# A change to a kernel

A Trainium2 kernel in Tile. Each change is traced through the code before it is run; then its result is given, and at the end why.

## The inputs

From the reference program:

~~~python
D_MODEL = 1024
BATCH = 1
SEQ = 2048
DEPTH = 1
DEC_BATCH = 1
DEC_SEQ = 32
PAST_LEN = 256
CHUNK = 64
BAND_CHUNKS = 8
A_WINDOW = BAND_CHUNKS * CHUNK
N_HEADS_A = 8
HEAD_DIM_A = 64
WIDTH_A = N_HEADS_A * HEAD_DIM_A
REL_CLIP = 256
N_HEADS_B = 4
KEY_DIM_B = 64
VAL_DIM_B = 128
WIDTH_BK = N_HEADS_B * KEY_DIM_B
WIDTH_BV = N_HEADS_B * VAL_DIM_B
GATE_RANK = 16
GATE_TAU = 16.0
GLA_BLOCK = 16
N_MEM = 256
N_HEADS_MEM = 4
HEAD_DIM_MEM = D_MODEL // N_HEADS_MEM
D_FF = -(-(8 * D_MODEL) // (3 * 256)) * 256
MIX_WIDTH = WIDTH_A + WIDTH_BV
IN_SIZES = (WIDTH_A, WIDTH_A, WIDTH_A, WIDTH_BK, WIDTH_BK, WIDTH_BV, GATE_RANK, WIDTH_BV)
IN_OFFSETS = tuple(int(v) for v in np.cumsum(IN_SIZES)[:-1])
IN_WIDTH = sum(IN_SIZES)
EPS = 1e-6
kernel_name = "hybrid_chunkband_gla_stream_step"
_drawn_inputs = setup_inputs
def setup_inputs(seed: int = 0) -> dict:
    key = jax.random.key(seed)
    ks = iter(jax.random.split(key, 40))
    nrm = lambda shape, scale: jax.random.normal(next(ks), shape, jnp.float32) * scale
    gain = lambda shape: 1.0 + nrm(shape, 0.05)
    a_keep = min(A_WINDOW, PAST_LEN)
    L = DEPTH
    return {
        "x_prompt": nrm((BATCH, SEQ, D_MODEL), 1.0),
        "x_sample": nrm((DEC_BATCH, DEC_SEQ, D_MODEL), 1.0),
        "mem_prompt": nrm((BATCH, N_MEM, D_MODEL), 1.0),
        "cache_a_k": nrm((L, DEC_BATCH, a_keep, N_HEADS_A, HEAD_DIM_A), 1.0),
        "cache_a_v": nrm((L, DEC_BATCH, a_keep, N_HEADS_A, HEAD_DIM_A), 1.0),
        "state_gla": nrm((L, DEC_BATCH, N_HEADS_B, KEY_DIM_B, VAL_DIM_B), 1.0),
        "cache_mem_k": nrm((L, DEC_BATCH, N_MEM, N_HEADS_MEM, HEAD_DIM_MEM), 1.0),
        "cache_mem_v": nrm((L, DEC_BATCH, N_MEM, N_HEADS_MEM, HEAD_DIM_MEM), 1.0),
        "g_pre_mix": gain((L, D_MODEL)),
        "w_in": nrm((L, D_MODEL, IN_WIDTH), D_MODEL ** -0.5),
        "rel_bias": nrm((L, N_HEADS_A, 2 * REL_CLIP + 1), 0.2),
        "w_alpha2": nrm((L, GATE_RANK, WIDTH_BK), GATE_RANK ** -0.5),
        "b_alpha": nrm((L, WIDTH_BK), 0.1),
        "g_gla_out": gain((L, WIDTH_BV)),
        "w_o": nrm((L, MIX_WIDTH, D_MODEL), MIX_WIDTH ** -0.5),
        "g_post_mix": gain((L, D_MODEL)),
        "g_pre_mem": gain((L, D_MODEL)),
        "g_mem": gain((L, D_MODEL)),
        "w_mq": nrm((L, D_MODEL, D_MODEL), D_MODEL ** -0.5),
        "w_mk": nrm((L, D_MODEL, D_MODEL), D_MODEL ** -0.5),
        "w_mv": nrm((L, D_MODEL, D_MODEL), D_MODEL ** -0.5),
        "w_mo": nrm((L, D_MODEL, D_MODEL), D_MODEL ** -0.5),
        "g_post_mem": gain((L, D_MODEL)),
        "g_pre_ffn": gain((L, D_MODEL)),
        "w_ffn_gate": nrm((L, D_MODEL, D_FF), D_MODEL ** -0.5),
        "w_ffn_up": nrm((L, D_MODEL, D_FF), D_MODEL ** -0.5),
        "w_ffn_down": nrm((L, D_FF, D_MODEL), D_FF ** -0.5),
        "g_post_ffn": gain((L, D_MODEL)),
    }
def setup_inputs(seed=0):
    import zlib
    import numpy as np
    out = dict(_drawn_inputs(seed))
    spreads = {}
    factors = {}
    for name, (base, spread) in spreads.items():
        noise = np.random.default_rng([zlib.crc32(name.encode()), seed]).standard_normal(out[name].shape)
        drawn = base * np.exp(spread * noise) if base else spread * noise
        out[name] = __import__('jax').numpy.asarray(drawn.astype(out[name].dtype))
    for name, factor in factors.items():
        out[name] = (out[name] * factor).astype(out[name].dtype)
    return out
~~~

## The kernel

This version passes the check below. Parts that the changes do not touch are left out, as marked.

~~~python
from contextlib import ExitStack
from functools import partial
import concourse.bass as bass
import concourse.tile as tile
from concourse import mybir
from concourse._compat import with_exitstack
F32 = mybir.dt.float32
F32R = mybir.dt.float32r
AF = mybir.ActivationFunctionType
ALU = mybir.AluOpType
AX = mybir.AxisListType
PSUM = bass.MemoryType.PSUM
DRAM = bass.MemoryType.DRAM
P = 128
D = 1024
KT = D // P
TP = 2048
TS = 32
T = TP + TS
HA = 8
HB = 4
NMEM = 256
DFF = 2816
NF = DFF // P
# ... lines 25 to 38 left out
def encoder_step(ctx, tc, ins, outs):
    nc = tc.nc
    PE, ACT, DVE, POOL, SP = nc.tensor, nc.scalar, nc.vector, nc.gpsimd, nc.sync
    ACT.preload_act_table_set("natural_log_exp_and_others")
    cpool = ctx.enter_context(tc.tile_pool(name="cpool", bufs=1))
    wph = ctx.enter_context(ExitStack())
    wp = wph.enter_context(tc.tile_pool(name="wpool", bufs=4))
    dpool = ctx.enter_context(tc.tile_pool(name="dpool", bufs=1, space=DRAM))
    RW = dict(reuse_waits="tile")
    PRI = 4000
    QLEAD = 0.5
    ident = cpool.tile([P, P], F32, name="ident")
    with tc.high_priority(offset=2 * PRI):
        SP.dma_start(ident, ins["c_ident"])
    ones = cpool.tile([P, P], F32, name="ones")
    DVE.memset(ones, 1.0)
    eps_t = cpool.tile([P, 1], F32, name="eps_t")
    DVE.memset(eps_t, EPS)
    gains = {}
# ... lines 58 to 60 left out
        gains[gname] = gt
    flip = [0]
    lo_set = [[nc.gpsimd, nc.vector, nc.gpsimd]]
    def split(hi, lo, src, lo_eng=None):
        ACT.copy(hi, src)
        if lo_eng is None:
            flip[0] += 1
            lo_eng = lo_set[0][flip[0] % len(lo_set[0])]
        lo_eng.tensor_tensor(out=lo, in0=src, in1=hi.bitcast(F32), op=ALU.subtract)
    def rstd_of(pool, ps_ap, n, count, name, bufs=2):
        r = pool.tile([P, n], F32, tag="rstd", name=name, bufs=bufs)
        ACT.activation(r, ps_ap, AF.Ln, bias=eps_t, scale=1.0 / count)
        ACT.activation(r, r, AF.Exp, scale=-0.5)
        return r
    def norm_fm(pool, pspool, xs, n, name, tag="dense", rbufs=2):
        acc = pool.tile([P, n], F32, tag="nacc", name=name + "_acc")
# ... lines 77 to 80 left out
                sq = pool.tile([P, n], F32, tag="nsq", name=f"{name}_sq{k}")
                ACT.activation(sq, xs[k], AF.Square)
                (POOL if k % 2 else DVE).tensor_tensor(out=acc, in0=acc, in1=sq, op=ALU.add)
        ps = pspool.tile([P, 512], F32, tag=tag, name=name + "_ps")
# ... lines 85 to 92 left out
    def w_piece(wp, src, name, lo_eng=None):
        kk, m = src.shape[1], src.shape[2]
        with tc.high_priority(offset=PRI):
            raw = wp.tile([P, 544], F32, tag="wraw", name=name + "_r")[:, : kk * m].rearrange("p (k m) -> p k m", k=kk)
            SP.dma_start(raw, src)
            w = wp.tile([P, 2, 544], F32R, tag="wsp", name=name + "_s")
# ... lines 99 to 102 left out
    def load_w(wp, src, c0, width, name, lo_eng=None):
        kk = 544 // max(width, 128)
        res = []
        for k0 in range(0, KT, kk):
# ... lines 107 to 110 left out
    def mm3(ps, parts, first=True, last=True, skip=False):
        seq = []
        for (lh, ll), (rh, rl) in parts:
            seq += [(lh, rh), (lh, rl), (ll, rh)]
        for i, (a, b) in enumerate(seq):
            PE.matmul(ps, lhsT=a, rhs=b, start=first and i == 0, stop=last and i == len(seq) - 1, skip_group_check=skip)
    def weave(*lists, lead=1.0):
        todo = [((i + 0.5) / len(items) * (1.0 if li else lead), li, i, it) for li, items in enumerate(lists) for i, it in enumerate(items)]
        return [it for *_, it in sorted(todo, key=lambda x: x[:3])]
    BLK = [(0, 512), (512, 512), (1024, 512), (1536, 544)]
    NB = len(BLK)
# ... lines 122 to 136 left out
    CB = [(i * 416, 416) for i in range(5)]
    h2d = [dpool.tile([D, n], F32, name=f"h2d{b}") for b, (_, n) in enumerate(CB)]
    x2d = [dpool.tile([D, n], F32, name=f"x2d{b}") for b, (_, n) in enumerate(CB)]
# ... lines 140 to 142 left out
    def pieces(blocks, t0, t1):
        res = []
        for b, (s, n) in enumerate(blocks):
            lo, hi = max(t0, s), min(t1, s + n)
            if lo < hi:
                res.append((b, lo - s, hi - s, lo - t0))
        return res
    win = ins["w_in"][0]
    with ExitStack() as ph:
        lp = ph.enter_context(tc.tile_pool(name="al", bufs=2))
        kp = ph.enter_context(tc.tile_pool(name="ac", bufs=1))
        up = ph.enter_context(tc.tile_pool(name="au", bufs=3))
        gp = ph.enter_context(tc.tile_pool(name="ag", bufs=1))
        mp = ph.enter_context(tc.tile_pool(name="am", bufs=10))
        sp = ph.enter_context(tc.tile_pool(name="as", bufs=2))
        xp = ph.enter_context(tc.tile_pool(name="ax", bufs=5))
        pb = ph.enter_context(tc.tile_pool(name="apb", bufs=2, space=PSUM))
        pq = ph.enter_context(tc.tile_pool(name="apq", bufs=1, space=PSUM))
        po_ = ph.enter_context(tc.tile_pool(name="apo", bufs=1, space=PSUM))
        pd = ph.enter_context(tc.tile_pool(name="apd", bufs=2, space=PSUM))
        pm = ph.enter_context(tc.tile_pool(name="apm", bufs=2, space=PSUM))
        def xtile(name):
            return xp.tile([P, 1088], F32, tag="xw", name=name)
        def norm_tile(src, tn, g, x_dst, h_dst, name, t_in=None, t_out=None, dst=None):
# ... lines 167 to 199 left out
            mv = [mp.tile([P, 2, 544], F32R, tag="mov", name=f"mv0_{k}") for k in range(KT)]
# ... lines 201 to 220 left out
        def load_mov(src, n, name, order=range(KT)):
# ... lines 222 to 225 left out
                m_ = mp.tile([P, 2, 544], F32R, tag="mov", name=f"{name}_{k}")
# ... lines 227 to 243 left out
                    ps = pd.tile([P, 512], F32, tag="dense", name=f"{name}_ps{ci}")
# ... lines 245 to 256 left out
                    pst = pd.tile([P, 512], F32, tag="dense", name=f"kst{cc}_{j}")
# ... lines 258 to 270 left out
                    ps = pd.tile([P, 512], F32, tag="dense", name=f"{name}_ps{ti}")
# ... lines 272 to 276 left out
                        pst = pd.tile([P, 512], F32, tag="dense", name=f"{name}_lps{ti}")
# ... lines 278 to 424 left out
                        ptp = pq.tile([P, 4, P], F32, tag="pt", name=f"pt{t}_{h}_{j0}")
# ... lines 426 to 442 left out
            pst = pq.tile([P, 4, P], F32, tag="pt", name=f"kcp_{c}")
# ... lines 444 to 460 left out
                ptp = pq.tile([P, 4, P], F32, tag="pt", name=f"spt_{h}")
# ... lines 462 to 500 left out
            sg = gp.tile([P, 512], F32, tag="sg", name=name + "_sg")
# ... lines 502 to 592 left out
        def attn(b):
# ... lines 594 to 602 left out
            order = (0, 4, 1, 2, 3) if b == NB - 1 else (0, 1, 2, 3)
# ... lines 604 to 607 left out
            items = [partial(gates, order[0])]
# ... lines 609 to 619 left out
        def out_proj(b):
            s, n = BLK[b]
            chunks = even_split(n, 512)
            mv, y, ys, accs = {}, [], [], []
            order = (4, 5, 6, 7, 0, 1, 2, 3)
            def first():
# ... lines 626 to 629 left out
            def square(k, name):
                if k == 0:
                    ACT.activation(accs[0][:, 0], ys[0], AF.Square)
                else:
                    sq = sp.tile([P, 544], F32, tag="st", name=f"{name}_{b}_{k}")[:, :n]
                    ACT.activation(sq, ys[k], AF.Square)
                    DVE.tensor_tensor(out=accs[0][:, 0], in0=accs[0][:, 0], in1=sq, op=ALU.add)
            def rstd(name):
                acc, c0 = accs[0], 0
# ... lines 639 to 644 left out
            def tile_m(m):
                w = load_w(wp, ins["w_o"][0], m * P, P, f"wo{b}_{m}")
                c0 = 0
                for ci, cn in enumerate(chunks):
                    ps = pd.tile([P, 512], F32, tag="dense", name=f"wops{b}_{m}_{ci}")
# ... lines 650 to 653 left out
            def resid(j):
                acc = accs[0]
                for k in (2 * j, 2 * j + 1):
                    xr = sp.tile([P, 544], F32, tag="hr", name=f"x0r{b}_{k}")[:, :n]
# ... lines 658 to 662 left out
            def scale(j):
                acc = accs[0]
                for k in (2 * j, 2 * j + 1):
                    DVE.scalar_tensor_tensor(out=ys[k], in0=ys[k], scalar=gains["g_pre_mem"][:, k : k + 1], in1=acc[:, 1], op0=ALU.mult, op1=ALU.mult)
                    SP.dma_start(h1d[b][k * P : (k + 1) * P, :], ys[k])
            fin = [partial(rstd, "sqa")] + [partial(resid, j) for j in range(4)] + [partial(rstd, "sqb")] + [partial(scale, j) for j in range(4)]
            return [first], [partial(tile_m, m) for m in range(KT)], fin
        def mem_kv():
            mv = []
            def first(tag):
                mv.clear()
                for k2 in range(KT // 2):
                    m_ = mp.tile([P, 2, 544], F32R, tag="mov", name=f"mm{tag}_{k2}")
                    for j in range(2):
                        raw = sp.tile([P, 544], F32, tag="hr", name=f"mm{tag}_r{k2}_{j}")[:, :NMEM]
# ... lines 678 to 681 left out
            def key(m):
                w = load_w(wp, ins["w_mk"][0], m * P, P, f"wmk{m}")
                ps = pd.tile([P, 512], F32, tag="dense", name=f"mkps{m}")
# ... lines 685 to 688 left out
                for j in range(2):
                    pst = pd.tile([P, 512], F32, tag="dense", name=f"mkt{m}_{j}")
# ... lines 691 to 697 left out
                    ps = pd.tile([P, 512], F32, tag="dense", name=f"mvps{g4}_{tt}")
# ... lines 699 to 704 left out
        def mem_q0():
            n = CB[0][1]
            mv = {}
            def first():
# ... lines 709 to 711 left out
                ps = pd.tile([P, 512], F32, tag="dense", name=f"mqps0_{m}")
# ... lines 713 to 726 left out
        for b in range(NB):
# ... lines 728 to 733 left out
            if b < NB - 2:
                dense = proj(b + 1, mvs[b + 1]) + pre
            elif b == NB - 2:
                kv1, kv2 = mem_kv()
                o1, o2, fin = out_proj(0)
                dense = proj(b + 1, mvs[b + 1])
                dense = dense[:-2] + o1 + dense[-2:] + o2 + kv1[:1] + weave(fin, kv1[1:])
            else:
# ... lines 742 to 744 left out
                dense = p1 + p2 + kv2[:1] + weave(pfin, kv2[1:]) + o1 + o2 + q0[:1] + weave(fin, q0[1:])
# ... lines 746 to 749 left out
    with ExitStack() as ph:
        hp = ph.enter_context(tc.tile_pool(name="bh", bufs=3, **RW))
        kv = ph.enter_context(tc.tile_pool(name="bkv", bufs=1, **RW))
        sp = ph.enter_context(tc.tile_pool(name="bs", bufs=2, **RW))
        mpa = ph.enter_context(tc.tile_pool(name="bma", bufs=6, **RW))
        mpb = ph.enter_context(tc.tile_pool(name="bmb", bufs=4, **RW))
        xp1 = ph.enter_context(tc.tile_pool(name="bx1", bufs=8, **RW))
        mp = ph.enter_context(tc.tile_pool(name="bmo", bufs=9, **RW))
        np_ = ph.enter_context(tc.tile_pool(name="bn", bufs=2, **RW))
        xps = [ph.enter_context(tc.tile_pool(name="bx0", bufs=8, **RW)), xp1]
        pd = ph.enter_context(tc.tile_pool(name="bpd", bufs=3, space=PSUM, **RW))
        pt = ph.enter_context(tc.tile_pool(name="bpt", bufs=1, space=PSUM, **RW))
        ps_ = ph.enter_context(tc.tile_pool(name="bps", bufs=2, space=PSUM, **RW))
        pv_ = ph.enter_context(tc.tile_pool(name="bpv", bufs=1, space=PSUM, **RW))
        pn = ph.enter_context(tc.tile_pool(name="bpn", bufs=1, space=PSUM, **RW))
        kTp = kv.tile([P, 2, KT, NMEM], F32R, name="kTp")
        vTp = kv.tile([P, 2, 2, D], F32R, name="vTp")
        def load_kv():
            for q in range(4):
                raw = sp.tile([P, 2, NMEM], F32, tag="kvr", name=f"kr{q}", bufs=3)
                SP.dma_start(raw, mkd[q * 256 : (q + 1) * 256, :].rearrange("(m p) n -> p m n", p=P))
                split(kTp[:, 0, 2 * q : 2 * q + 2], kTp[:, 1, 2 * q : 2 * q + 2], raw)
            for q in range(4):
                raw = sp.tile([P, 2, NMEM], F32, tag="kvr", name=f"vr{q}", bufs=3)
                SP.dma_start(raw, mvd[:, q * 256 : (q + 1) * 256].rearrange("(t p) n -> p t n", p=P))
                split(vTp[:, 0, :, q * 256 : (q + 1) * 256], vTp[:, 1, :, q * 256 : (q + 1) * 256], raw)
        def mem_h(b):
            s, n = CB[b]
            mv = []
            for k in range(KT):
                raw = hp.tile([P, 416], F32, tag="hr", name=f"h1_{b}_{k}")
                for bb, lo, hi, off in pieces(BLK, s, s + n):
                    SP.dma_start(raw[:, off : off + hi - lo], h1d[bb][k * P : (k + 1) * P, lo:hi])
                m_ = (mpa if k < 5 else mpb).tile([P, 2, 416], F32R, tag="mov", name=f"m2_{b}_{k}")
# ... lines 784 to 786 left out
        def mem_q(b, mv, m):
            w = load_w(wp, ins["w_mq"][0], m * P, P, f"wmq{b}_{m}")
            ps = pd.tile([P, 512], F32, tag="dense", name=f"mqps{b}_{m}")
# ... lines 790 to 793 left out
        def mem_attn(b):
# ... lines 795 to 800 left out
            mo = []
# ... lines 802 to 812 left out
            def head(h, q2, qfs):
                if npr < n:
# ... lines 815 to 817 left out
                    SP.dma_start(vs, ins["cache_mem_v"][0, 0].rearrange("(j p) h d -> p j h d", p=P)[:, :, h, :])
                    pst = pt.tile([P, 2, NMEM], F32, tag="tr", name=f"kst{h}")
                    for t in range(2):
                        for j in range(2):
                            PE.transpose(pst[:, j, t * P : (t + 1) * P], ksr[:, t, j * P : (j + 1) * P], ident)
                    ksT = sp.tile([P, 2, NMEM], F32, tag="kvr", name=f"ksT{h}", bufs=3)
                    ACT.copy(ksT, pst)
                prT = sp.tile([P, 2, 416], F32, tag="prT", name=f"prT{b}_{h}")
                for qi, (q0, nq, who) in enumerate(qt):
                    ps = ps_.tile([P, 512], F32, tag="sc", name=f"ms{b}_{h}_{qi}")
                    if who == "p":
                        mm3(ps[:nq, :NMEM], [((q2[j][:, 0, q0 : q0 + nq], q2[j][:, 1, q0 : q0 + nq]), (kTp[:, 0, 2 * h + j], kTp[:, 1, 2 * h + j])) for j in range(2)])
                    else:
                        for j in range(2):
                            PE.matmul(ps[:nq, :NMEM], lhsT=qfs[j][:, q0 : q0 + nq], rhs=ksT[:, j], start=j == 0, stop=j == 1)
                    st = sp.tile([P, 4], F32, tag="st4", name=f"mst{b}_{h}_{qi}", bufs=4)
                    DVE.tensor_reduce(out=st[:nq, 0:1], in_=ps[:nq, :NMEM], axis=AX.X, op=ALU.max, negate=True)
                    pr = sp.tile([P, NMEM], F32, tag="mpr", name=f"mpr{b}_{h}_{qi}", bufs=3)
                    ACT.activation(pr[:nq], ps[:nq, :NMEM], AF.Exp, bias=st[:nq, 0:1], accum_out=st[:nq, 1:2])
                    DVE.reciprocal(st[:nq, 2:3], st[:nq, 1:2])
                    DVE.tensor_scalar(out=pr[:nq], in0=pr[:nq], scalar1=st[:nq, 2:3], scalar2=None, op0=ALU.mult)
                    pp = pt.tile([P, 4, P], F32, tag="tr", name=f"mpt{b}_{h}_{qi}")
                    for j in range(2):
                        PE.transpose(pp[:, j, :nq], pr[:nq, j * P : (j + 1) * P], ident[:nq, :nq])
                    ACT.copy(prT[:, :, q0 : q0 + nq], pp[:, :2, :nq])
                prR = sp.tile([P, 2, 2, 416], F32R, tag="prR", name=f"prR{b}_{h}", bufs=1)
                split(prR[:, 0], prR[:, 1], prT, DVE)
                for j in range(2):
                    ps = pv_.tile([P, 512], F32, tag="pv", name=f"mpv{b}_{h}_{j}")
                    dc = slice((2 * h + j) * P, (2 * h + j + 1) * P)
                    mm3(ps[:, :npr], [((vTp[:, 0, t, dc], vTp[:, 1, t, dc]), (prR[:, 0, t, :npr], prR[:, 1, t, :npr])) for t in range(2)])
                    if npr < n:
                        for t in range(2):
                            PE.matmul(ps[:, npr:n], lhsT=vs[:, t, j * P : (j + 1) * P], rhs=prT[:, t, npr:n], start=t == 0, stop=t == 1)
                    m_ = ((mpa if len(mo) < 5 else mpb) if b == len(CB) - 1 else mp).tile([P, 2, 416], F32R, tag="mov", name=f"mo{b}_{h}_{j}")
                    ACT.copy(m_[:, 0], ps[:, :n])
                    DVE.tensor_tensor(out=m_[:, 1], in0=ps[:, :n], in1=m_[:, 0].bitcast(F32), op=ALU.subtract)
                    mo.append(m_)
            return mo, [lambda h=h: head(h, *queries(h)) for h in range(4)]
        def mem_out(b, mo):
            s, n = CB[b]
            y = []
            def tile_m(m):
                w = load_w(wp, ins["w_mo"][0], m * P, P, f"wmo{b}_{m}")
                ps = pd.tile([P, 512], F32, tag="dense", name=f"mops{b}_{m}")
                mm3(ps[:, :n], [(w[k], (mo[k][:, 0], mo[k][:, 1])) for k in range(KT)])
                yt = xps[b % 2].tile([P, 416], F32, tag="xy", name=f"y2_{b}_{m}")
                DVE.tensor_copy(yt, ps[:, :n])
                y.append(yt)
            return [partial(tile_m, m) for m in range(KT)] + [partial(mem_fin, b, y)]
# ... lines 868 to 874 stand in the diff
                    for bb, lo, hi, off in pieces(BLK, s, s + n):
                        SP.dma_start(xr[:, off : off + hi - lo], x1d[bb][k * P : (k + 1) * P, lo:hi])
                    DVE.scalar_tensor_tensor(out=y[k], in0=y[k], scalar=gains["g_post_mem"][:, k : k + 1], in1=r, op0=ALU.mult, op1=ALU.mult)
                    (DVE if last and k % 2 else POOL).tensor_tensor(out=y[k], in0=y[k], in1=xr, op=ALU.add)
                    SP.dma_start(x2d[b][k * P : (k + 1) * P, :], y[k])
                r = norm_fm(np_, pn, y, n, f"n4_{b}")
                for k in range(KT):
                    DVE.scalar_tensor_tensor(out=y[k], in0=y[k], scalar=gains["g_pre_ffn"][:, k : k + 1], in1=r, op0=ALU.mult, op1=ALU.mult)
# ... lines 883 to 942 stand in the diff
            sub(DVE, b12, b22, b12)
            sub(DVE, b11, b22, b11)
            put(b11, DVE)
            put(b22, POOL)
            put(b12, DVE)
# ... lines 948 to 966 stand in the diff
                add(DVE, a21, a21, a22)
                put(a21)
                sub(DVE, a21, a22, a11)
                put(a21)
                sub(DVE, a21, a12, a21)
                put(a21)
                put(a11)
# ... lines 974 to 1086 stand in the diff
                    load_x2(xr[:, kh * HK : kh * HK + HK], kh, ci * n)
                res = []
                for i, (t, tn, _) in enumerate(rows(ci * n)):
                    xt = spare(1 + i, f"xtl{i}")[:, :, :P]
                    for hh in range(2):
                        pst = pt.tile([P, 4, P], F32, tag="tr", name=f"xtp{i}_{hh}")
                        for j in range(4):
                            PE.transpose(pst[:tn, j, :], xr[:, hh * 4 + j, t : t + tn], ident)
                        ACT.copy(xt[:tn, hh * 4 : hh * 4 + 4], pst[:tn])
                    res.append(xt)
# ... lines 1097 to 1103 stand in the diff
                for i, (t, tn, _) in enumerate(rw):
                    ACT.activation(r[:tn, i : i + 1], psn[:tn, i : i + 1], AF.Ln, bias=eps_t[:tn], scale=1.0 / D)
                    ACT.activation(r[:tn, i : i + 1], r[:tn, i : i + 1], AF.Exp, scale=-0.5)
# ... lines 1107 to 1152 stand in the diff
    i = np.arange(P)
    tall = np.zeros((P, 9, P), np.float32)
    mask = np.zeros((P, 7, 64), np.float32)
    u = i[:, None]
    c = i[None, :]
    for l in range(7):
        h = 64 >> l
        mid = (c // (2 * h)) * (2 * h) + h
        second = c >= mid
        tall[:, l + 1, :] = np.where(second, (u >= mid) & (u <= c), (u > c) & (u < mid))
        if l:
            j, q = u % 64, c[:, :64]
            mask[:, l - 1, :] = (j // (2 * h) == q // (2 * h)) & (j % (2 * h) < h) & (q % (2 * h) >= h)
    mask[:, 6, :] = i[:, None] % 64 == i[None, :64]
    tall[:, 0, :] = u <= c
    tall[:, 8, :] = u > c
    return {"c_ident": np.eye(P, dtype=np.float32), "c_anti": np.ascontiguousarray(np.eye(P, dtype=np.float32)[::-1]),
            "c_tall": tall.reshape(P, -1), "c_mask": mask.reshape(P, -1)}
def kernel(**inputs):
    import numpy as _np
    import concourse.bacc as _bacc
    import concourse.tile as _tile
    from concourse import mybir as _mybir
    from concourse.bass_utils import run_bass_kernel_spmd as _run
    nc = _bacc.Bacc("TRN2", target_bir_lowering=False, num_devices=1)
    arrays, ins, outs = {}, {}, {}
    host = {name: _np.ascontiguousarray(inputs[name]) for name in _INS}
    host["rel_rev"] = _np.ascontiguousarray(_np.asarray(inputs["rel_bias"])[0, :, ::-1])
    host.update(_constants(_np))
    for name, a in host.items():
        arrays[f"in_{name}_dram"] = a
        ins[name] = nc.dram_tensor(f"in_{name}_dram", a.shape, _mybir.dt.from_np(a.dtype), kind="ExternalInput").ap()
    for i, (name, shape) in enumerate(_OUTS):
        outs[name] = nc.dram_tensor(f"out_{i}_dram", shape, F32, kind="ExternalOutput").ap()
# ... lines 1187 to 1190 stand in the diff
~~~

## The check

Each version is built for the chip and then run in the instruction-level simulator with its race detector on. The run must end, and the outputs must be finite and agree with the reference within bounds. A version can fail by a data race, a semaphore race, a deadlock, NaN or inf, wrong values, a read of memory that it has not written, or a refusal by the build. The simulator fills memory that was never written with NaN and refuses most reads of bytes that still belong to an earlier tile. Tile gives a tile its slot at its first write; tiles of one tag take their slots in the order in which the code first writes them, while other ready work may be reordered; a deadlock over slots is found when the kernel is built. The race detector takes semaphore waits and drains, with what follows from them, as order. Queue order serves between TensorE's matmuls and transposes, except in the row-tile case below; on another engine it does not order a compute instruction's write after an earlier compute instruction's read, whatever the distance. It also counts as data races, when nothing orders them, two engines on one PSUM bank and 32-partition quadrant, reads included; two matmuls from different row tiles of one tiling mode into one bank and quadrant; and two Pool instructions in which different Q7 cores both read or both write the same 16 partitions, the cores being counted from each operand's start partition. A wait on an engine's compute instruction covers its earlier compute instructions. Most reads of SBUF or PSUM bytes last written under another tensor's name are refused, padding included.

## Change 1, to the kernel above

~~~diff
--- before.py
+++ after.py
@@ -868,7 +868,7 @@
         def mem_fin(b, y):
             s, n = CB[b]
             last = b == len(CB) - 1
-            with tc.high_priority(offset=2 * PRI if last else 0):
+            if True:
                 r = norm_fm(np_, pn, y, n, f"n3_{b}")
                 for k in range(KT):
                     xr = np_.tile([P, 416], F32, tag="xr", name=f"xr{b}_{k}")
@@ -883,60 +883,67 @@
                     SP.dma_start(h2d[b][k * P : (k + 1) * P, :], y[k])
         load_kv()
         mv = mem_h(1)
-        out = []
+        outp = []
         for b in range(len(CB)):
             mo, heads = mem_attn(b)
-            fill = [partial(mem_q, b + 1, mv, m) for m in range(KT)] if b + 1 < len(CB) else out
+            fill = [partial(mem_q, b + 1, mv, m) for m in range(KT)] if b + 1 < len(CB) else outp
             for it in weave(heads, fill, lead=QLEAD):
                 it()
             if b + 2 < len(CB):
                 mv = mem_h(b + 2)
-            out = mem_out(b, mo)
+            outp = mem_out(b, mo)
             if b != len(CB) - 2:
-                for it in out:
+                for it in outp:
                     it()
     wph.close()
     CF = [(0, 348), (696, 346), (1388, 346)]
     HK = KT // 2
-    UB, WRB, WSB, SGB = 3, 4, 8, 5
+    NG = NF // 2
+    WRB, WSB, SGB, CPB, GPB = 4, 7, 5, 6, 7
     with ExitStack() as ph:
-        def pool(name, bufs):
-            return ph.enter_context(tc.tile_pool(name=name, bufs=bufs, **RW))
-        mps = {i: pool(f"cm{i}", 1) for i in (5, 6)}
-        gp = pool("cg", 4)
-        wp = pool("cw", 4)
-        uu = pool("cu", UB)
-        sp = pool("cs", 4)
-        mps.update({i: pool(f"cm{i}", 1) for i in (4, 0, 1, 2, 3)})
-        up_ = pool("cp", 3)
-        np_ = pool("cn", 1)
-        xp = pool("cx", 2)
-        pd = ph.enter_context(tc.tile_pool(name="cpd", bufs=6, space=PSUM, **RW))
+        def pool(name):
+            return ph.enter_context(tc.tile_pool(name=name, bufs=1, **RW))
+        mps = {i: pool(f"cm{i}") for i in (4, 6)}
+        sp = pool("cs")
+        mps.update({i: pool(f"cm{i}") for i in (0, 1)})
+        wr = pool("cwr")
+        gp = pool("cg")
+        mps.update({i: pool(f"cm{i}") for i in (2, 3, 5)})
+        np_ = pool("cn")
+        ws = pool("cws")
+        up_ = pool("cp")
+        xp = pool("cx")
+        pd = ph.enter_context(tc.tile_pool(name="cpd", bufs=1, space=PSUM, **RW))
         pt = ph.enter_context(tc.tile_pool(name="cpt", bufs=1, space=PSUM, **RW))
         pn = ph.enter_context(tc.tile_pool(name="cpn", bufs=1, space=PSUM, **RW))
         def sub(eng, out, a, b):
             eng.tensor_tensor(out=out, in0=a, in1=b, op=ALU.subtract)
         def add(eng, out, a, b):
             eng.tensor_tensor(out=out, in0=a, in1=b, op=ALU.add)
-        def stage(name):
-            return gp.tile([P, HK, 348], F32, tag="stage", name=name)
-        def ffn_raw(b):
+        def out(f, *a):
+            with tc.high_priority(offset=2 * PRI):
+                f(*a)
+        order = list(range(6))
+        def banks(first_use, release, name):
+            ids = [order.pop(0) for _ in first_use]
+            res = {c: (i, pd.tile([P, 512], F32, tag=f"d{i}", name=f"{name}_{c}")) for c, i in zip(first_use, ids)}
+            order.extend(res[c][0] for c in release)
+            return {c: t for c, (_, t) in res.items()}
+        def stage(name, shape=(HK, 348), dt=F32):
+            return gp.tile([P, *shape], dt, tag="stage", name=name, bufs=GPB)
+        def small(pool, tag, name, bufs, n):
+            return pool.tile([P, 348], F32, tag=tag, name=name, bufs=bufs)[:, :n]
+        def ffn_raw(b, which):
             s, n = CF[b]
             raw = {}
-            for kh, c in ((0, 0), (0, 1), (1, 1), (1, 0)):
+            for kh, c in which:
                 r = stage(f"hr{b}_{kh}{c}")
                 for bb, lo, hi, off in pieces(CB, s + c * n, s + c * n + n):
                     SP.dma_start(r[:, :, off : off + hi - lo], h2d[bb][kh * 512 : kh * 512 + 512, lo:hi].rearrange("(k p) n -> p k n", p=P))
                 raw[kh, c] = r[:, :, :n]
             return raw
-        def ffn_ops(b, raw):
-            n = CF[b][1]
+        def seven_mov(raw, put):
             b11, b12, b22, b21 = raw[0, 0], raw[0, 1], raw[1, 1], raw[1, 0]
-            ops = []
-            def put(src, eng):
-                m_ = mps[len(ops)].tile([P, 2, HK, 348], F32R, tag="mov", name=f"mf{b}_{len(ops)}")
-                split(m_[:, 0, :, :n], m_[:, 1, :, :n], src, eng)
-                ops.append((m_[:, 0, :, :n], m_[:, 1, :, :n]))
             put(b11, DVE)
             sub(DVE, b11, b12, b11)
             put(b11, DVE)
@@ -948,19 +955,29 @@
             put(b21, POOL)
             sub(DVE, b21, b21, b11)
             put(b21, DVE)
+        def ffn_ops(b, raw):
+            n = CF[b][1]
+            ops = []
+            def put(src, eng):
+                m_ = mps[len(ops)].tile([P, 2, HK, 348], F32R, tag="mov", name=f"mf{b}_{len(ops)}")
+                split(m_[:, 0, :, :n], m_[:, 1, :, :n], src, eng)
+                ops.append((m_[:, 0, :, :n], m_[:, 1, :, :n]))
+            seven_mov(raw, put)
             return ops
-        def unit_w(src, g, name):
+        def seven_w(srcs, name):
             with tc.high_priority(offset=PRI):
-                raw = []
-                for kh in range(2):
-                    r = wp.tile([P, HK, 2, P], F32, tag="wraw", name=f"{name}_r{kh}", bufs=WRB)
-                    SP.dma_start(r, src[kh * 512 : kh * 512 + 512, g * 256 : g * 256 + 256].rearrange("(k p) m -> p k m", p=P).rearrange("p k (a m) -> p k a m", a=2))
-                    raw.append(r)
-                a11, a21, a12, a22 = raw[0][:, :, 0], raw[0][:, :, 1], raw[1][:, :, 0], raw[1][:, :, 1]
+                q = []
+                for kh, parts in enumerate(srcs):
+                    kk, m = parts[0].shape[1] * len(parts), parts[0].shape[-1]
+                    r = wr.tile([P, kk, 2, m], F32, tag="wraw", name=f"{name}_r{kh}", bufs=WRB)
+                    for i, v in enumerate(parts):
+                        SP.dma_start(r[:, i * kk // len(parts) : (i + 1) * kk // len(parts)], v)
+                    q += [r[:, :, 0], r[:, :, 1]]
+                a11, a21, a12, a22 = q
                 ops = []
-                def put(v, eng=None):
-                    w = wp.tile([P, 2, HK, P], F32R, tag="wsp", name=f"{name}_s{len(ops)}", bufs=WSB)
-                    split(w[:, 0], w[:, 1], v, eng)
+                def put(v):
+                    w = ws.tile([P, 2, kk, m], F32R, tag="wsp", name=f"{name}_s{len(ops)}", bufs=WSB)
+                    split(w[:, 0], w[:, 1], v)
                     ops.append((w[:, 0], w[:, 1]))
                 put(a11)
                 sub(DVE, a11, a11, a21)
@@ -974,113 +991,180 @@
                 put(a12)
                 put(a22)
             return ops
-        def prod(ps, w, m, first, last):
-            mm3(ps, [((w[0][:, k], w[1][:, k]), (m[0][:, k], m[1][:, k])) for k in range(HK)], first, last, not first)
-        def small(pool, tag, name, bufs):
-            return pool.tile([P, 348], F32, tag=tag, name=name, bufs=bufs)
-        def unit(w, m, n, name, dst):
-            X, Y, Z = (pd.tile([P, 512], F32, tag="dense", name=f"{name}_{c}")[:, :n] for c in "XYZ")
-            cp = [small(sp, "cp", f"{name}_c{i}", 4)[:, :n] for i in range(3)]
-            prod(X, w[0], m[0], True, True)
-            ACT.copy(cp[0], X)
-            prod(Y, w[1], m[1], True, True)
-            ACT.copy(cp[1], Y)
-            prod(X, w[2], m[2], False, True)
-            ACT.copy(cp[2], X)
-            prod(Y, w[3], m[3], False, True)
-            add(DVE, dst[0, 1], cp[2], Y)
-            prod(X, w[4], m[4], False, True)
-            add(DVE, dst[1, 1], cp[1], X)
-            prod(Z, w[5], m[5], True, True)
-            add(DVE, dst[0, 0], cp[0], Z)
-            prod(X, w[6], m[6], False, True)
-            return X
+        def seven(make, n, name, copies, sums):
+            R = range(len(copies))
+            use = [f"{c}{r}" for c in "XYZ" for r in R]
+            ps = banks(use, [f"{c}{r}" for c in "YZX" for r in R], name)
+            ps = {c: t[:, :n] for c, t in ps.items()}
+            for i, c in enumerate("XYXYXZX"):
+                first = i in (0, 1, 5)
+                for r in R:
+                    mm3(ps[f"{c}{r}"], make(i, r), first, True, not first)
+                for r in R:
+                    if i < 3:
+                        copies[r](i, ps[f"{c}{r}"])
+                    else:
+                        sums[r](i, ps[f"{c}{r}"])
         QS = ((0, 1), (1, 1), (0, 0), (1, 0))
-        ops = ffn_ops(0, ffn_raw(0))
+        SUM = {3: (0, 1), 4: (1, 1), 5: (0, 0), 6: (1, 0)}
+        COPY = {3: 2, 4: 1, 5: 0}
+        def unit(w, ops, n, name, dst, last):
+            cp = [small(sp, "cp", f"{name}_c{i}", CPB, n) for i in range(3)]
+            def make(i, r):
+                return [((w[i][0][:, k], w[i][1][:, k]), (ops[i][0][:, k], ops[i][1][:, k])) for k in range(HK)]
+            def sums(i, ps):
+                if i == 6:
+                    last(ps)
+                else:
+                    out(add, DVE, dst[SUM[i]], cp[COPY[i]], ps)
+            seven(make, n, name, [lambda i, ps: out(ACT.copy, cp[i], ps)], [sums])
+        raw = ffn_raw(0, ((0, 0), (0, 1), (1, 1), (1, 0)))
+        with tc.high_priority(offset=PRI):
+            ops = ffn_ops(0, raw)
+        late = []
         for b, (s, n) in enumerate(CF):
+            last = b == len(CF) - 1
             ssqs, silu = {}, []
-            acc = [xp.tile([P, KT, 348], F32, tag="acc", name=f"acc{b}_{ci}") for ci in range(2)]
-            def gate_up(g, own=False):
-                sg = {q: small(sp, "sg", f"sg{b}_{g}_{q[0]}{q[1]}", SGB)[:, :n] for q in QS}
-                up = {q: small(up_, "up", f"up{b}_{g}_{q[0]}{q[1]}", 3)[:, :n] for q in QS[:3]}
-                X = unit(unit_w(ins["w_ffn_gate"][0], g, f"wg{b}_{g}"), ops, n, f"pg{b}_{g}", sg)
+            acc = [xp.tile([P, KT, 348], F32, tag="acc", name=f"acc{b}_{ci}", bufs=2) for ci in range(2)]
+            def gate(g):
+                sg = {q: small(sp, "sg", f"sg{b}_{g}_{q[0]}{q[1]}", SGB, n) for q in QS}
+                act = lambda q, x: silu.append(ACT.activation(sg[q], x, AF.Silu))
+                unit(col_w("w_ffn_gate", g, f"wg{b}_{g}"), ops, n, f"pg{b}_{g}", sg, lambda ps: act((1, 0), ps))
+                for q in QS[:3]:
+                    act(q, sg[q])
+                return sg
+            def col_w(src, g, name):
+                return seven_w([[ins[src][0][kh * 512 : kh * 512 + 512, g * 256 : g * 256 + 256].rearrange("(k p) (a m) -> p k a m", p=P, a=2)] for kh in range(2)], name)
+            def up(g, sg):
+                v = {q: small(up_, "up", f"up{b}_{g}_{q[0]}{q[1]}", 3, n) for q in QS[:3]}
+                def mult(q, x):
+                    DVE.tensor_tensor(out=sg[q], in0=sg[q], in1=x, op=ALU.mult)
+                unit(col_w("w_ffn_up", g, f"wu{b}_{g}"), ops, n, f"pu{b}_{g}", v, lambda ps: mult((1, 0), ps))
+                for q in QS[:3]:
+                    mult(q, v[q])
+            def u_plain(g, sg):
+                u = {}
+                for j in range(2):
+                    t = stage(f"u{b}_{g}_{j}", (2, 2, 348), F32R)
+                    for ci in range(2):
+                        u[j, ci] = (t[:, 0, ci, :n], t[:, 1, ci, :n])
                 for q in QS:
-                    silu.append(ACT.activation(sg[q], sg[q] if q != (1, 0) else X, AF.Silu))
-                up[1, 0] = unit(unit_w(ins["w_ffn_up"][0], g, f"wu{b}_{g}"), ops, n, f"pu{b}_{g}", up)
-                u = [(gp if own else uu).tile([P, 2, 2, 348], F32R, tag="stage" if own else "u", name=f"u{b}_{g}_{j}") for j in range(2)]
-                for q in QS:
-                    DVE.tensor_tensor(out=sg[q], in0=sg[q], in1=up[q], op=ALU.mult)
-                    ut = u[q[0]][:, :, q[1], :n]
-                    split(ut[:, 0], ut[:, 1], sg[q], POOL)
+                    split(*u[q], sg[q], POOL)
                 return u
+            def u_seven(g, sg, home):
+                res = []
+                def put(src, _):
+                    if not home or home[-1][1] == 2:
+                        home.append([stage(f"u{b}_{g}_{len(res)}", (2, 2, 348), F32R), 0])
+                    t, i = home[-1]
+                    home[-1][1] += 1
+                    split(t[:, 0, i, :n], t[:, 1, i, :n], src, POOL)
+                    res.append((t[:, 0, i, :n], t[:, 1, i, :n]))
+                seven_mov(sg, put)
+                return res
             def down_w(f):
                 row = []
                 with tc.high_priority(offset=PRI):
-                    raw_d = wp.tile([P, KT, P], F32, tag="wraw", name=f"wd{b}_{f}_r", bufs=WRB)
+                    raw_d = wr.tile([P, KT, P], F32, tag="wraw", name=f"wd{b}_{f}_r", bufs=WRB)
                     SP.dma_start(raw_d, ins["w_ffn_down"][0][f * P : (f + 1) * P, :].rearrange("p (k m) -> p k m", k=KT))
                     for q in range(2):
-                        w = wp.tile([P, 2, HK, P], F32R, tag="wsp", name=f"wd{b}_{f}_{q}", bufs=WSB)
+                        w = ws.tile([P, 2, HK, P], F32R, tag="wsp", name=f"wd{b}_{f}_{q}", bufs=WSB)
                         split(w[:, 0], w[:, 1], raw_d[:, q * HK : q * HK + HK])
                         row += [(w[:, 0, i], w[:, 1, i]) for i in range(HK)]
                 return row
-            def square(ci, m):
+            def square(ci, m, eng=DVE, b=b, n=n, acc=acc, ssqs=ssqs):
                 if m == 0:
-                    ssqs[ci] = small(np_, "nacc", f"ssq{b}_{ci}", 2)[:, :n]
+                    ssqs[ci] = small(np_, "nacc", f"ssq{b}_{ci}", 2, n)
                     ACT.activation(ssqs[ci], acc[ci][:, m, :n], AF.Square)
                 else:
-                    sq = small(np_, "nsq", f"sq{b}_{ci}_{m}", 1)[:, :n]
+                    sq = small(sp, "cp", f"sq{b}_{ci}_{m}", CPB, n)
                     ACT.activation(sq, acc[ci][:, m, :n], AF.Square)
-                    add(DVE, ssqs[ci], ssqs[ci], sq)
+                    add(eng, ssqs[ci], ssqs[ci], sq)
             def down(gs, us, cis=(1, 0), dn=None):
                 dn = dn or [down_w(2 * g + j) for g in gs for j in range(2)]
-                us = [ut for u in us for ut in u]
                 for ci in cis:
                     for m in range(KT):
-                        ps = pd.tile([P, 512], F32, tag="dense", name=f"pdn{b}_{gs[0]}_{m}_{ci}")
-                        mm3(ps[:, :n], [(row[m], (ut[:, 0, ci, :n], ut[:, 1, ci, :n])) for row, ut in zip(dn, us)])
-                        if gs[0] == 0:
-                            DVE.tensor_copy(acc[ci][:, m, :n], ps[:, :n])
-                        else:
-                            add(DVE, acc[ci][:, m, :n], acc[ci][:, m, :n], ps[:, :n])
-                        if gs[-1] == NF // 2 - 1:
+                        ps = banks("X", "X", f"pdn{b}_{gs[0]}_{m}_{ci}")["X"]
+                        mm3(ps[:, :n], [(row[m], us[i // 2][i % 2, ci]) for i, row in enumerate(dn)])
+                        out(add, DVE, acc[ci][:, m, :n], acc[ci][:, m, :n], ps[:, :n])
+                        if last and gs[-1] == NG - 1:
                             square(ci, m)
-                            if last and ci == 0:
+                            if ci == 0:
                                 ACT.mul(acc[ci][:, m, :n], acc[ci][:, m, :n], gains["g_post_ffn"][:, m : m + 1])
                 return dn
+            def down_pair(g, us):
+                for h in range(2):
+                    srcs = [[ins["w_ffn_down"][0][(2 * (g + k) + j) * P : (2 * (g + k) + j + 1) * P, :].rearrange("p (o a h m) -> p o a h m", o=1, a=2, h=2)[:, :, :, h] for k in range(2)] for j in range(2)]
+                    w = seven_w(srcs, f"wd{b}_{g}_{h}")
+                    def make(i, r):
+                        return [((w[i][0][:, k, r * P : r * P + P], w[i][1][:, k, r * P : r * P + P]), us[k][i]) for k in range(2)]
+                    def dst(q, r):
+                        return acc[q[1]][:, q[0] * HK + h * 2 + r, :n]
+                    def copies(r):
+                        def f(i, ps):
+                            to = dst({2: (0, 1), 1: (1, 1), 0: (0, 0)}[i], r)
+                            if g == 0:
+                                out(ACT.copy, to, ps)
+                            else:
+                                c = small(sp, "cp", f"pd{b}_{g}_{h}_{r}_c{i}", CPB, n)
+                                out(ACT.copy, c, ps)
+                                out(add, POOL, to, to, c)
+                        return f
+                    def sums(r):
+                        def f(i, ps):
+                            to = dst(SUM[i], r)
+                            if g == 0 and i == 6:
+                                out(DVE.tensor_copy, to, ps)
+                            else:
+                                out(add, DVE, to, to, ps)
+                        return f
+                    seven(make, n, f"pdn{b}_{g}_{h}", [copies(0), copies(1)], [sums(0), sums(1)])
             def rows(c0):
-                res, t = [], 0
-                while t < n:
-                    g0 = s + c0 + t
-                    tn = min(P, n - t, TP - g0 if g0 < TP else P)
-                    res.append((t, tn, outs["y_p"][0, g0 : g0 + tn, :] if g0 < TP else outs["y_s"][0, g0 - TP : g0 - TP + tn, :]))
-                    t += tn
-                return res
+                return [(t, min(P, n - t), t) for t in range(0, n, P)]
             def load_x2(dst, kh, c0):
                 for bb, lo, hi, off in pieces(CB, s + c0, s + c0 + n):
                     SP.dma_start(dst[:, :, off : off + hi - lo], x2d[bb][kh * 512 : kh * 512 + 512, lo:hi].rearrange("(k p) n -> p k n", p=P))
             def spare(i, name):
                 return mps[i].tile([P, KT, 348], F32, tag="mov", name=name)
-            def finish(ci, xrs, yos, pools):
+            def closing(b=b, s=s, n=n, acc=acc, ssqs=ssqs, square=square):
+                def sq(ci, m):
+                    for mm in (m, m + 1):
+                        square(ci, mm, POOL if mm % 2 else DVE)
+                def stats():
+                    ACT.preload_act_table_set("natural_log_exp_and_others")
+                    for ci in (1, 0):
+                        psn = pn.tile([P, 512], F32, tag="dense", name=f"n5_{b}_{ci}_ps")
+                        PE.matmul(psn[:, :n], lhsT=ones, rhs=ssqs[ci], start=True, stop=True)
+                        ACT.activation(ssqs[ci], psn[:, :n], AF.Ln, bias=eps_t, scale=1.0 / D)
+                        ACT.activation(ssqs[ci], ssqs[ci], AF.Exp, scale=-0.5)
+                def scale(ci, k0):
+                    a, c0 = acc[ci], s + ci * n
+                    for k in (k0, k0 + 1):
+                        xr = small(np_, "xr", f"xr{b}_{ci}_{k}", 2, n)
+                        for bb, lo, hi, off in pieces(CB, c0, c0 + n):
+                            SP.dma_start(xr[:, off : off + hi - lo], x2d[bb][k * P : (k + 1) * P, lo:hi])
+                        DVE.scalar_tensor_tensor(out=a[:, k, :n], in0=a[:, k, :n], scalar=gains["g_post_ffn"][:, k : k + 1], in1=ssqs[ci], op0=ALU.mult, op1=ALU.mult)
+                        add(POOL, a[:, k, :n], a[:, k, :n], xr)
+                    SP.dma_start(outs["y_t"][k0 * P : k0 * P + 2 * P, c0 : c0 + n].rearrange("(k p) n -> p k n", p=P), a[:, k0 : k0 + 2, :n])
+                one = [partial(sq, ci, m) for ci in (1, 0) for m in range(0, KT, 2)]
+                two = [partial(scale, ci, k) for ci in (1, 0) for k in range(0, KT, 2)]
+                return [one[:4], one[4:] + [stats], two[:3], two[3:6], two[6:]]
+            def finish(ci, xrs):
                 a = acc[ci]
                 psn = pn.tile([P, 512], F32, tag="dense", name=f"n5_{b}_{ci}_ps")
                 PE.matmul(psn[:, :n], lhsT=ones, rhs=ssqs[ci], start=True, stop=True)
-                r = rstd_of(np_, psn[:, :n], n, D, f"n5_{b}_{ci}_r", 1)
+                r = ssqs[ci]
+                ACT.activation(r, psn[:, :n], AF.Ln, bias=eps_t, scale=1.0 / D)
+                ACT.activation(r, r, AF.Exp, scale=-0.5)
                 for kh in range(2):
                     xr = xrs(kh)
                     load_x2(xr, kh, ci * n)
                     for kk in range(HK):
                         k = kh * HK + kk
                         DVE.scalar_tensor_tensor(out=a[:, k, :n], in0=a[:, k, :n], scalar=gains["g_post_ffn"][:, k : k + 1], in1=r, op0=ALU.mult, op1=ALU.mult)
-                        add(DVE if last and k % 2 else POOL, a[:, k, :n], a[:, k, :n], xr[:, kk, :n])
-                for i, (t, tn, dst) in enumerate(rows(ci * n)):
-                    yo = yos(i)
-                    for hh in range(2):
-                        pool, tag = pools[hh % len(pools)]
-                        pst = pool.tile([P, 4, P], F32, tag=tag, name=f"yt{b}_{ci}_{t}_{hh}")
-                        for j in range(4):
-                            PE.transpose(pst[:tn, j, :], a[:, hh * 4 + j, t : t + tn], ident)
-                        (ACT.copy if hh else DVE.tensor_copy)(yo[:tn, hh * 4 : hh * 4 + 4], pst[:tn])
-                    SP.dma_start(dst, yo[:tn])
+                        add(DVE if k % 2 else POOL, a[:, k, :n], a[:, k, :n], xr[:, kk, :n])
+                    c0 = s + ci * n - TL
+                    SP.dma_start(outs["y_t"][kh * 512 : kh * 512 + 512, c0 : c0 + n].rearrange("(k p) n -> p k n", p=P), a[:, kh * HK : kh * HK + HK, :n])
             def residual_rows(ci):
                 xr = spare(0, "xrl")
                 for kh in range(2):
@@ -1097,7 +1181,7 @@
                 return res
             def finish_rows(ci, xts):
                 rw = rows(ci * n)
-                psn = pd.tile([P, 512], F32, tag="dense", name="nl_ps")
+                psn = pn.tile([P, 512], F32, tag="dense", name="nl_ps")
                 for i, (t, tn, _) in enumerate(rw):
                     PE.matmul(psn[:tn, i : i + 1], lhsT=ssqs[ci][:, t : t + tn], rhs=ones[:, 0:1], start=True, stop=True)
                 r = np_.tile([P, 4], F32, tag="rl", name="rl")
@@ -1107,46 +1191,62 @@
                 pst = {}
                 for hh in range(2):
                     for i, (t, tn, _) in enumerate(rw):
-                        pst[i, hh] = pd.tile([P, 4, P], F32, tag="dense", name=f"ytl{i}_{hh}")
+                        pst[i, hh] = banks("X", "X", f"ytl{i}_{hh}")["X"].rearrange("p (a b) -> p a b", a=4)
                         for j in range(4):
                             PE.transpose(pst[i, hh][:tn, j, :], acc[ci][:, hh * 4 + j, t : t + tn], ident)
                 for i, (t, tn, dst) in enumerate(rw):
                     for hh in range(2):
                         xv = xts[i][:tn, hh * 4 : hh * 4 + 4]
                         DVE.scalar_tensor_tensor(out=xv, in0=pst[i, hh][:tn], scalar=r[:tn, i : i + 1], in1=xv, op0=ALU.mult, op1=ALU.add)
-                    SP.dma_start(dst, xts[i][:tn])
-            last = b == len(CF) - 1
-            held = None
-            for g in range(NF // 2):
-                u = gate_up(g, last and g == NF // 2 - 1)
+                    SP.dma_start(outs["y_l"][dst : dst + tn, :].rearrange("t (a b) -> t a b", a=KT), xts[i][:tn])
+            def rest():
+                for it in late.pop(0) if late else ():
+                    it()
+            todo, plain, pair = [], {}, []
+            for g in range(NG):
+                sg = gate(g)
+                rest()
+                for f in todo:
+                    f()
+                todo = []
+                up(g, sg)
+                if g < NG - 3:
+                    if g % 2 == 0:
+                        home, pair = [], []
+                    pair.append(u_seven(g, sg, home))
+                    if g % 2:
+                        todo = [partial(down_pair, g - 1, pair)]
+                else:
+                    plain[g] = u_plain(g, sg)
+                    if g == NG - 3:
+                        todo = [partial(down, [g], [plain[g]])]
+                rest()
                 if not last:
-                    if g == NF // 2 - 3:
-                        raw = ffn_raw(b + 1)
-                    if g == NF // 2 - 1:
+                    if g == NG - 2:
+                        raw = ffn_raw(b + 1, ((0, 0), (0, 1), (1, 1)))
+                    if g == NG - 1:
+                        raw.update(ffn_raw(b + 1, ((1, 0),)))
                         ops = ffn_ops(b + 1, raw)
-                if g and not (last and g == NF // 2 - 1):
-                    down([g - 1], [held])
-                    held = None
-                if g < NF // 2 - 1 or not last:
-                    held = u
             if not last:
-                down([NF // 2 - 1], [held])
-                for ci in (1, 0):
-                    finish(ci, lambda kh: stage(f"x2r{b}_{ci}_{kh}"), lambda i: stage(f"yo{b}_{ci}_{i}").rearrange("p k n -> p (k n)")[:, :D].rearrange("p (a b) -> p a b", a=KT), [(pt, "tr"), (pn, "dense")])
+                for g in (NG - 2, NG - 1):
+                    down([g], [plain[g]])
+                late = closing()
             else:
-                gs, us = [NF // 2 - 2, NF // 2 - 1], [held, u]
+                gs = [NG - 2, NG - 1]
+                us = [plain[g] for g in gs]
                 xts = residual_rows(0)
                 dn = down(gs, us, (1,))
                 xr1 = spare(4, "xr1")
                 with tc.issue_after(silu[-1].ins):
                     ACT.preload_act_table_set("natural_log_exp_and_others")
-                finish(1, lambda kh: xr1[:, kh * HK : kh * HK + HK], lambda i: spare(5 + i % 2, f"yo{b}_{i}")[:, :, :P], [(pt, "tr"), (pn, "dense")])
+                finish(1, lambda kh: xr1[:, kh * HK : kh * HK + HK])
                 down(gs, us, (0,), dn)
                 finish_rows(0, xts)
 _INS = ["x_prompt", "x_sample", "mem_prompt", "cache_a_k", "cache_a_v", "state_gla", "cache_mem_k", "cache_mem_v",
         "g_pre_mix", "w_in", "w_alpha2", "b_alpha", "g_gla_out", "w_o", "g_post_mix", "g_pre_mem", "g_mem",
         "w_mq", "w_mk", "w_mv", "w_mo", "g_post_mem", "g_pre_ffn", "w_ffn_gate", "w_ffn_up", "w_ffn_down", "g_post_ffn"]
-_OUTS = [("y_p", (1, TP, D)), ("y_s", (1, TS, D)), ("a_k_p", (1, 1, 512, 8, 64)), ("a_v_p", (1, 1, 512, 8, 64)),
+TL = 346
+_OUTS = [("y_t", (D, T - TL)), ("y_l", (TL, D)), ("a_k_p", (1, 1, 512, 8, 64)), ("a_v_p", (1, 1, 512, 8, 64)),
          ("gla_p", (1, 1, 4, 64, 128)), ("mem_k", (1, 1, 256, 4, 256)), ("mem_v", (1, 1, 256, 4, 256)),
          ("a_k_s", (1, 1, 32, 8, 64)), ("a_v_s", (1, 1, 32, 8, 64)), ("gla_s", (1, 1, 4, 64, 128))]
 def _constants(np):
@@ -1187,4 +1287,6 @@
     with _tile.TileContext(nc, schedule_with_timeline_sim=True) as tc:
         encoder_step(tc, ins, outs)
     r = _run(nc, [arrays], core_ids=[0])
-    return tuple(r.results[0][f"out_{i}_dram"] for i in range(len(_OUTS)))
+    o = [r.results[0][f"out_{i}_dram"] for i in range(len(_OUTS))]
+    y = _np.concatenate([o[0][:, : T - 2 * TL].T, o[1], o[0][:, T - 2 * TL :].T])
+    return (y[None, :TP], y[None, TP:], *o[2:])
~~~

### Trace

1. Hunks in order.
 - `mem_fin`: `tc.high_priority(...)` becomes `if True:`; priority only.
 - `out` becomes `outp`; constants become `WRB, WSB, SGB, CPB, GPB = 4, 7, 5, 6, 7` (`WSB` was 8).
 - Pools: all `bufs=1` with per-tile `bufs`; PSUM tags `d0`..`d5` replace `dense` with 6 buffers; `banks`, `out`, `stage`, `small` are new.
 - `ffn_raw`, `seven_mov`, `seven_w`: the seven-product scheme is generalised; tags `stage`, `wraw`, `wsp`.
 - `seven`, `unit`, `gate`, `up`, `u_plain`, `u_seven`, `down_pair`, `closing`, `finish`: loop rewritten; tags `sg`, `cp`, `up`, `acc`, `nacc`, `xr`.
 - Outputs: `y_p`, `y_s` become `y_t` (1024, 1734) and `y_l` (346, 1024), joined on the host.

2. `outp`: does any printed use of the old list survive? `fill` reads `outp`, the loop reads `outp`, and the later `def out(f, *a)` is a function used only in the last phase. Closed by `outp = mem_out(b, mo)`.

3. PSUM space: six tags `d0`..`d5` with one buffer each, `pt` one, `pn` one: 8 banks of 8. A `unit` pops 3 ids and returns 3; from [0..5] the list becomes [3,4,5,1,2,0]. `down_pair` pops six and returns six. `banks("X", "X", ...)` rotates one. `order` never runs dry.

4. Product algebra in `seven`, letters `XYXYXZX`: trip 0 gives X=P0 and copy 0; trip 1 Y=P1, copy 1; trip 2 X=P0+P2, copy 2; trip 3 Y=P1+P3 and (0,1)=copy 2+Y; trip 4 X adds P4 and (1,1)=copy 1+X; trip 5 Z=P5 and (0,0)=copy 0+Z; trip 6 X adds P6, giving (1,0). `COPY = {3: 2, 4: 1, 5: 0}` repeats the removed lines. X, Y and Z are in different banks, so no start flag clears another group's bits, which the Trainium skill's PSUM page says happens only within a bank and its quadrants.

5. `down_pair` indices: `srcs` takes rows `(2*(g+k)+j)*P`, j choosing the contraction half and k the group. `make` pairs `w[i][0][:, k, r*P:...]` with `us[k][i]`: same k. Weight columns are a*512+h*256+r*128, and `dst` uses `q[0]*HK + h*2 + r`, that is 4a+2h+r. Consistent. Piece shapes: `kk`=2, `m`=256, so `[P,2,2,256]` is 4096 B, as is the column form `[P,4,2,128]`.

6. `acc` initialisation: at g == 0 the pair call copies trips 0, 1, 2 into (0,0), (1,1), (0,1) by `ACT.copy` and trip 6 into (1,0) by `tensor_copy`. Trips 3, 4, 5 add into the three already written. Every (q, h, r) is written before it is added to, and the later plain `down` only adds. Closed.

7. `acc` reuse: two slots, and the previous block's `acc` is read by `late`. Five lists are popped: two at g=0, two at g=1, the fifth before `todo` at g=2. The first write of the new `acc` is `down_pair(0)`, which sits in that `todo`. The code order is safe.

8. `stage`, 7 slots. A pair makes 14 operands, two per tile, 7 tiles. `down_pair(0)` is coded at g=2 before `u_seven(2)`, so the slots come back. At g=9: `plain[9]` 2 tiles plus 3 raw is 5; at g=10 `plain[10]` makes 7, and raw (1,0) is an eighth. Can it starve? `b22` and `b12` have their last use at `put(b22, POOL)` and `put(b12, DVE)`, both before `put(b21, POOL)`, so one of them frees a slot without needing `b21`. `down([9])` would free some as well. Closed.

9. `sg`, 5 slots: four are live, and the next `gate` follows the `u_seven` or `u_plain` that releases them. `cp`, 6 slots: three per unit; a square takes one and frees it. Closed.

10. SBUF bytes per partition, padded to 32: `cm` 7×11136=77952; `stage` 7×5568=38976; `sg` and `cp` 11×1408=15488; `wraw` 16384; `wsp` 7×4096=28672; `up` 4224; `nacc` and `xr` 5632, `rl` 32; `acc` 22272. Sum 209632. `ident`, `ones`, `eps_t` add 1056, giving 210688 of about 212992 (the Trainium skill's 208 KiB usable). The gains' lines are left out; about 2.3 KB remains for small vectors. Fits, as far as is printed; an eighth `wsp` buffer would not.

11. `wsp` with 7 slots. In a `unit` each of the seven operands is used in one product and released; fine. A one-group `down` uses two `down_w`, 4 tiles; fine. What of the last block? `gs = [NG - 2, NG - 1]` and `dn = down(gs, us, (1,))`, where `dn = dn or [down_w(2 * g + j) for g in gs for j in range(2)]` makes 4 `down_w`. Each runs `for q in range(2)` with `ws.tile(..., tag="wsp", ..., bufs=WSB)`: 8 tiles. First-write order is f18q0, f18q1, f19q0, f19q1, f20q0, f20q1, f21q0, f21q1. Seven get slots; f21q1 is the eighth.

12. Can one of the seven be released first? `dn` is used again in `down(gs, us, (0,), dn)`, so a q0 tile is released only after the ci=0 product with m=3, a q1 tile only after ci=0 m=7. Product m=4 of ci=1 needs `row[4]` of all four rows, hence f21q1. ci=1 m=0..3 can run without it.

13. Could ci=0 m=0..3 be scheduled ahead of ci=1 m=4..7 and so free a q0 tile? Banks: call the rotation o0..o5. ci=1 m=0..7 takes o0,o1,o2,o3,o4,o5,o0,o1. `finish(1)` takes only `pn`. ci=0 m=0..3 takes o2,o3,o4,o5. m=0 and m=1 could run early; m=2 needs o4, whose tag has one buffer and whose earlier tile is ci=1 m=4. That tile may be started with rows f18..f20, but it cannot be finished or evacuated without f21q1. m=3 on o5 is blocked likewise by ci=1 m=5. So no q0 tile is ever released.

14. The cycle: f21q1 waits for a `wsp` slot; every slot waits for at least ci=0 m=3; that waits for bank o5 behind ci=1 m=5; and that waits for f21q1. Reordering does not break it. The old `WSB` of 8 held exactly these 8 tiles.

15. Remaining place: output columns. Blocks 0 and 1 write `y_t` 0..1387; `finish(1)` writes from 1388+346-346=1388 to 1733; `y_l` holds tokens 1388..1733. The concatenation restores order 0..2079. Closed.

16. Ranking: arithmetic, output assembly, `acc` and `stage` close. The `wsp` shortage in the last block holds on every schedule and would be found while slots are allotted at build. The forecast is a deadlock over slots, with an unseen detail of the builder as the only doubt.

Verdict before the run: it deadlocks (chance of passing: 5 in 100).

### Result

The version deadlocked.

~~~text
DeadlockException: Deadlock detected!
Tile wd2_21_1_37643 (needed by I-37644, InstTensorCopy from kernel.py::65) is waiting for a slot of tag 'wsp' of pool 'cws' (bufs=7); all of that tag's slots are held by wd2_18_0_37616, wd2_18_1_37619, wd2_19_0_37624, wd2_19_1_37627, wd2_20_0_37632, wd2_20_1_37635, wd2_21_0_37640.
Tile pdn2_9_2_0_X_37842 (needed by I-37843, InstMatmult from kernel.py::116) is waiting for a slot of tag 'd2' of pool 'cpd' (bufs=1); all of that tag's slots are held by pdn2_9_4_1_X_37713.
Tile pdn2_9_3_0_X_37860 (needed by I-37861, InstMatmult from kernel.py::116) is waiting for a slot of tag 'd3' of pool 'cpd' (bufs=1); all of that tag's slots are held by pdn2_9_5_1_X_37730.
Tile pdn2_9_4_0_X_37878 (needed by I-37879, InstMatmult from kernel.py::116) is waiting for a slot of tag 'd4' of pool 'cpd' (bufs=1); all of that tag's slots are held by pdn2_9_6_1_X_37747.
Tile pdn2_9_5_0_X_37896 (needed by I-37897, InstMatmult from kernel.py::116) is waiting for a slot of tag 'd5' of pool 'cpd' (bufs=1); all of that tag's slots are held by pdn2_9_7_1_X_37764.
If the tiles on a line above must be live at the same time, raise bufs= for their tag or give some of them another tag.
  line 1287, in kernel: with _tile.TileContext(nc, schedule_with_timeline_sim=True) as tc:
~~~

## Trying a fix

Steps 11 to 14 already found this fault. The message's `wd2_21_1` is their eighth tile f21q1, the seven holders from `wd2_18_0` to `wd2_21_0` fill `WSB` = 7, and the waits on `d4` and `d5` behind `pdn2_9_6_1` and `pdn2_9_7_1` are step 13's bank rotation, shifted by two.

~~~diff
--- before.py
+++ after.py
@@ -1069,5 +1069,8 @@
                     SP.dma_start(raw_d, ins["w_ffn_down"][0][f * P : (f + 1) * P, :].rearrange("p (k m) -> p k m", k=KT))
                     for q in range(2):
-                        w = ws.tile([P, 2, HK, P], F32R, tag="wsp", name=f"wd{b}_{f}_{q}", bufs=WSB)
+                        if last and f == NF - 1 and q == 1:
+                            w = stage(f"wd{b}_{f}_{q}", (2, HK, P), F32R)
+                        else:
+                            w = ws.tile([P, 2, HK, P], F32R, tag="wsp", name=f"wd{b}_{f}_{q}", bufs=WSB)
                         split(w[:, 0], w[:, 1], raw_d[:, q * HK : q * HK + HK])
                         row += [(w[:, 0, i], w[:, 1, i]) for i in range(HK)]
~~~

Seven weight tiles stay in `wsp` and the eighth, 4096 bytes, takes a 5568-byte `stage` slot, so the SBUF total is unchanged. In the last block `stage` holds at most six tiles of `plain[8]`, `plain[9]` and `plain[10]`, and no next raw block is loaded, so the seventh slot is free without any wait on the new tile. Every other `down` holds four weight tiles. What remains is the risk of a space or value fault that the build error hid. Chance of passing: 83 in 100.

The patched version passed the check.

The run confirms that seven `wsp` slots suffice once the tile for f = 21, q = 1 lives in `stage`, and that the build error hid no value fault for this check; the patched version was not run on a chip. The patch cures the fault for the check. `WSB` stays 7 and the change stays whole; it takes one `stage` slot that is otherwise idle at the end of the last block. Earlier in that block the pairs fill all seven `stage` slots, and the last pair's tiles are released by `down_pair(6)`, which does not need the new tile.

## Why change 1 failed

Tiles that must be live at the same time need as many slots in their tag, which is the rule that the message's closing advice states. A list kept for a second pass keeps all of its tiles live until that pass reads them. Before the change `WSB` was 8, exactly the number of weight tiles that `dn` holds in the last block, so the first pass never needed the second to release one.

On a chip. The build stops while the instructions are being ordered, so no program exists and nothing reaches a chip.

The trace in hindsight. The forecast was right. Steps 11 to 14 decided it: the count of tiles against slots, the second `down` that keeps them, and step 13's exclusion of a reordering through the banks. One detail is false: step 1 calls `stage` and `small` new, but the diff removes an earlier definition of each, so both are changed, not new; `stage` also goes from its pool's 4 buffers to `GPB` = 7. Nothing later rests on it. Step 9 leaves out that each of the two `h` passes of `down_pair` takes six `cp` tiles when g is above 0, exactly `CPB`. Step 10 rests partly on the unprinted gains. The patched version's pass, with the same buffer counts, settles the space question and the closings on `stage`, `acc`, `cp` and the output order within this check.

To carry over. When a change lowers a tag's `bufs`, count the tiles of that tag that must be live at the same time, above all where a list such as `dn` is kept for a second pass, and check whether PSUM tags stop that pass from running early.
